# A change to a kernel

A Trainium2 kernel in raw Bass. Each change is traced through the code before it is run; then its result is given, and at the end why.

## The inputs

From the reference program:

~~~python
D_MODEL = 1024
BATCH = 1
SEQ = 256
DEPTH = 2
CHUNK = 64
N_META = 16
ROPE_THETA = 10000.0
EPS = 1e-6
A_HEADS = 4
A_DK = 128
A_DV = 128
A_CONV = 4
B_HEADS = 4
B_DH = 128
IDX_HEADS = 8
IDX_DIM = 64
TOPK_MAX = 256
TOPK_DIV = 4
Q_BLOCK = 64
D_FF = 2816
FFN_CONV = 3
A_WIDTH = A_HEADS * A_DV
B_WIDTH = B_HEADS * B_DH
IN_SPLITS = (A_HEADS * A_DK, A_HEADS * A_DK, A_WIDTH, A_WIDTH, A_HEADS, A_HEADS,
             B_WIDTH, B_DH, B_DH, IDX_HEADS * IDX_DIM, IDX_DIM, IDX_HEADS)
IN_COLS = sum(IN_SPLITS)
SPLIT_POINTS = tuple(int(c) for c in np.cumsum(IN_SPLITS)[:-1])
BLOCK = 128
A_HEADS_2 = 8
A_HEAD_DIM = 64
A_WIDTH_2 = A_HEADS_2 * A_HEAD_DIM
DILATED = ((128, 1), (512, 4), (2048, 16))
B_WIDTH_2 = D_MODEL - A_WIDTH_2
SCONV_WIDTH = 3
IN_SPLITS_2 = (A_WIDTH_2, A_WIDTH_2, A_WIDTH_2, B_WIDTH_2, B_WIDTH_2, B_WIDTH_2)
IN_WIDTH = sum(IN_SPLITS_2)
RET_HEADS = 4
RET_KDIM = D_MODEL // RET_HEADS
RET_VDIM = 2 * D_MODEL // RET_HEADS
RET_CHUNK = 128
def setup_inputs(seed=0):
    out = dict(first_inputs(seed))
    for name, value in second_inputs(seed + 1).items():
        if name != "x":
            out[name + "_2"] = value
    return out
def setup_inputs(seed=0):
    import zlib
    import numpy as np
    out = dict(_drawn_inputs(seed))
    spreads = {}
    factors = {'a_out_norm': 3.113,
     'q_norm': 5.896,
     'k_norm': 7.864,
     'even_q_gain_2': 8.0,
     'even_k_gain_2': 8.0,
     'odd_norm_2': 3.732,
     'ret_gn_gain_2': 7.271,
     'ffn_norm_2': 3.486}
    for name, (base, spread) in spreads.items():
        noise = np.random.default_rng([zlib.crc32(name.encode()), seed]).standard_normal(out[name].shape)
        drawn = base * np.exp(spread * noise) if base else spread * noise
        out[name] = __import__('jax').numpy.asarray(drawn.astype(out[name].dtype))
    for name, factor in factors.items():
        out[name] = (out[name] * factor).astype(out[name].dtype)
    return out
~~~

## The kernel

This version passes the check below. Parts that the changes do not touch are left out, as marked.

~~~python
import math
from contextlib import ExitStack
import numpy as np
import concourse.bass as bass
from concourse import mybir
F32 = mybir.dt.float32
F32R = mybir.dt.float32r
ACT = mybir.ActivationFunctionType
ALU = mybir.AluOpType
AX = mybir.AxisListType.X
ds = bass.ds
P = 128
# ... lines 13 to 65 left out
    put("cols", col)
    put("half", (p[:, None] // 64 == p[None, :] // 64))
    def angles(dim, n_tok):
        inv = (1.0 / (f(10000.0) ** (np.arange(0, dim, 2, dtype=f) / f(dim)))).astype(f)
        return (np.arange(n_tok, dtype=f)[:, None] * inv[None, :]).astype(f)
    for name, dim in (("a", P), ("i", IDX_DIM)):
        ang = angles(dim, T)
        rows = p % (dim // 2)
        put("cos_" + name, np.cos(ang).T[rows])
        sign = np.where(p % dim < dim // 2, -1.0, 1.0)
        put("sin_" + name, sign[:, None] * np.sin(ang).T[rows])
    for l in UPPER:
        s, c = p[:, None], p[None, :]
        put(f"level{l}", (s >> (l + 1) == c >> (l + 1)) & ((c >> l) % 2 == 1) & ((s >> l) % 2 == 0))
    put("upto", p[:, None] <= p[None, :])
    q = np.arange(SEQ).reshape(2, P).T
    limit = (q // CHUNK + 1) * CHUNK
    barred = np.where(np.arange(SEQ)[None, None, :] < limit[:, :, None], 0.0, INVALID)
    put("barred0", barred[:, 0, 0:P])
    put("barred1", barred[:, 1, :])
    first, first_at = np.concatenate(parts, 1), dict(at)
    parts.clear()
    at.clear()
    t, s = np.arange(SEQ)[:, None], np.arange(SEQ)[None, :]
    back = t - s
    count = sum(((back >= 0) & (back % d == 0) & (back // d <= w // d)).astype(f) for w, d in ((128, 1), (512, 4), (2048, 16)))
    put("count", count.reshape(2, P, SEQ).transpose(1, 0, 2))
    put("unseen", np.where(count > 0, 0.0, -BIG).reshape(2, P, SEQ).transpose(1, 0, 2))
    half = P
    inv = (f(10000.0) ** (-np.arange(half, dtype=f) / f(half))).astype(f)
    ang = (np.arange(SEQ, dtype=f)[:, None] * inv[None, :]).astype(f)
    put("cos_r", np.cos(ang).T)
    put("sin_r", np.sin(ang).T)
    for h in range(4):
        log_g = np.log1p(-(2.0 ** (-5.0 - h)))
        dec = np.where(back >= 0, np.exp(log_g * np.maximum(back, 0)), 0.0) * 256 ** -0.5
        dec = dec.T.reshape(2, P, SEQ)
        put(f"decay{h}", np.concatenate([dec[0], dec[1][:, P:]], 1))
    second = np.concatenate(parts, 1)
    return {"arrays": {"c1": first, "c2": second}, "places": (first_at, at, first.shape[1], second.shape[1])}
def plan_aux(jobs):
    place, used, q = {}, [0] * 4, 0
    for job in jobs:
        n, names = job[1:] if isinstance(job, tuple) else (1, [job])
        step = len(names) // 4
        for name in names:
            used[q % 4] += 1
            place[name] = (q % 4, used[q % 4], step)
            q += 1
        for b in range(4):
            used[b] += (n - 1) * step
    return place, used
class Own:
    def __init__(self, eng, sem):
        self.eng, self.sem, self.base, self.n = eng, sem, 0, 0
    def done(self, ins):
        ins.then_inc(self.sem, 1)
        self.n += 1
        return self.n
    def wait(self, n=None):
        self.eng.wait_ge(self.sem, self.base + (self.n if n is None else n))
JOBS = (
    ["ms1", "ssq", "ssk", "ta", "sik", "gc", "gb0", "gb1", "tv"]
    + ["kk0", "qk0", "kk1", "qk1"] + ["gb2", "kk2", "qk2"]
# ... lines 130 to 136 stand in the diff
PLACE, AUX_PER = plan_aux(JOBS)
IX_HEADS = (
    tuple(tuple(range(e, IDX_HEADS, 2)) for e in range(2)),
    tuple((4 * (e // 2) + e % 2, 4 * (e // 2) + e % 2 + 2) for e in range(4)),
)
JOBS2 = (
    ["ems"] + [f"eq{c}" for c in range(4)] + ["e00", "e01"] + [f"e1{e}" for e in range(4)] + [f"et0{g}" for g in range(2)]
    + [f"et1{g}{b}" for g in range(2) for b in range(2)] + ["ev0", "ev1", "emf", "oms"]
    + [f"os{h}" for h in range(4)] + [f"oo{h}{e}" for h in range(4) for e in range(2)]
    + [f"ow{h}" for h in range(4)] + ["omf"]
)
PLACE.update(plan_aux(JOBS2)[0])
PER = {
    "panel_in": 16 * M_LAYER, "whi": 4 * M_LAYER, "wlo": 4 * M_LAYER, "whi_used": 2 * M_LAYER, "panel_done": 2 * M_LAYER,
    "lin_read": R_LAYER, "ab_in": 16, "iab": 1,
    "sq": DC, "rstd": 2, "n": 2 * DC, "nh": DC, "nl": DC,
    "conv": 12, "silu": 3, "sq_heads": 2, "sq_att": 1, "sq_ik": 1, "rn": 2, "roots": 2, "stored_q": 16, "roots_q": 16, "stored_k": 16, "roots_k": 16, "qk_unit": 2, "att_unit": 3,
    "sp_in": 1, "sp_ln": 1, "gt": 2, "eg": 4, "dec": 3, "kdx": 1, "qe": 1,
    "rates_out": 3 * 16, "rates_in": 3 * 16, "rates_exp": 1, "rope_cos": 4, "rope_sin": 4, "swapped": 2 * 4 * 16, "keys_crossed": 2 * 16, "queries_crossed": 2 * 16, "rope": 4, "score": 6, "ml": 2 * len(UPPER), "mt_out": 3 * 16, "mt_in": 3 * 16, "solved": 1, "bt_out": 2 * 16, "b_out": 3 * 16, "x_back": 2 * 16, "a_back": 3 * 16,
    "nmx": 3, "soft": 2, "pn": 3, "ob_h": 3, "sqo": 3, "rno": 4, "oa": 4, "oa_h": 4, "oa_l": 4,
    "gates": 12, "y": 8, "yh": 4, "yl": 4,
    "tap": 2 * 11, "gate_silu": 2 * 11, "ah": 2 * 11, "al": 2 * 11,
    "act_own": 0, "dve_own": 0,
}
PER["act_own"] = 4
PER["dve_own"] = 158
SECOND = ("xh", "xl", "sqs", "xg", "xgs", "ufirst", "c2_in", "sq2", "rstd2", "n2", "nh2", "nl2", "raw2", "esq", "ern", "eunit", "enmx", "esoft", "epn", "eob_h", "egh", "econv",
          "eb_h", "eb_l", "oraw", "orot", "osc", "osq", "osum", "ovar", "ogate", "og_h", "og_l", "tap2", "silu2", "conv2", "ah2", "al2")
def bf(ap, axis, shape):
    return ap.unsqueeze(axis).to_broadcast(shape)
def build(nc, a, places, out):
    ctx = ExitStack()
    consts_at1, consts_at2, n1, n2 = places
    with ctx:
        sem = {name: ctx.enter_context(nc.semaphore(name)) for name in PER if name not in ("panel_in", "lin_read")}
        for name in ("ident_in", "gain_in", "x_in0", "x_in1", "x_in2", "x_in3", "ones_in", "tables_in", "rates_loaded", "zeroed", "blank", "scratch", "gains_in", "gains2_in", "par_in", "stored", "cleared", "pe_stood", "dve_stood", *SECOND):
            sem[name] = ctx.enter_context(nc.semaphore(name))
        panel_in = [ctx.enter_context(nc.semaphore(f"panel_in{i}")) for i in range(4)]
        lin_read = [ctx.enter_context(nc.semaphore(f"lin_read{i}")) for i in range(4)]
        aux_full = [ctx.enter_context(nc.semaphore(f"aux_full{i}")) for i in range(4)]
        aux_read = [ctx.enter_context(nc.semaphore(f"aux_read{i}")) for i in range(4)]
        lin = [ctx.enter_context(nc.psum_tensor(f"lin{i}", [P, 512], F32)) for i in range(4)]
        aux = [ctx.enter_context(nc.psum_tensor(f"aux{i}", [P, 512], F32)) for i in range(4)]
        base = nc.sbuf_usable_end - nc.sbuf_bytes_remaining
        base = (base + 63) // 64 * 64
        def tile(name, shape, at, dt=F32):
            size = 4 * int(np.prod(shape[1:]))
            assert at % 32 == 0 and at + size <= nc.sbuf_usable_end, (name, at + size - nc.sbuf_usable_end)
            return nc.alloc_sbuf_tensor_at(name, shape, dt, offset=at), (at + size + 31) // 32 * 32
        hT, o = tile("hT", [P, DC, T], base)
        nH, o = tile("nH", [P, DC, T], o, F32R)
        nL, o = tile("nL", [P, DC, T], o, F32R)
        stage, o = tile("stage", [P, 2, DC, PANEL], o)
        wH, o = tile("wH", [P, 2, DC, PANEL], o, F32R)
        wL, o = tile("wL", [P, 2, DC, PANEL], o, F32R)
        c1, o = tile("c1", [P, n1], o)
        par, o = tile("par", [P, 2 * DEPTH, 2 * P], o)
        rates, o = tile("rates", [P, DEPTH, 8], o)
        parL, o = tile("parL", [P, 2 * P + 8], o)
        o = (o + 63) // 64 * 64
        arena = o
        def const(name, n, parts=P):
            return c1[0:parts, consts_at1[name]:consts_at1[name] + n]
        ident, ones = const("ident", P), const("ones", P)
# ... lines 201 to 428 left out
        def multiply(pe, m, s, rnd, groups, width, start=True, stop=True, banks=lin, late=None, behind_first=False, rows_=P, between=None):
# ... lines 430 to 441 left out
            if between:
                between()
# ... lines 444 to 532 left out
        def _(sp):
# ... lines 534 to 550 left out
            def layer(l):
# ... lines 552 to 584 left out
                def gate(i, s):
                    load(sp, m0 + M_GATE + i, s, whole(w_gate, l, DC, i * 512 + s * PANEL))
# ... lines 587 to 602 left out
                gate(0, 0)
# ... lines 604 to 606 left out
                gate(0, 1)
# ... lines 608 to 622 left out
                gate(1, 0)
                gate(1, 1)
# ... lines 625 to 627 left out
                with sp.Fori(2, 4) as i:
                    for s in range(2):
                        gate(i, s)
# ... lines 631 to 738 left out
        def _(pe):
# ... lines 740 to 760 left out
            def layer(l):
# ... lines 762 to 815 left out
                def gate(i, slots=(0, 1), between=None):
                    for s in slots:
                        multiply(pe, m0 + M_GATE + i, s, r0 + R_GATE + i, halves(s, nH[:, :, ts], nL[:, :, ts]), w_ts, between=between)
# ... lines 819 to 859 left out
                                    t.then_inc(filled(f"ix{j}{e}"), 1)
                def below(level):
                    for b in (1, 2):
                        if level > UPPER[0]:
                            pe.wait_ge(*read(f"X{b}_{level - 1}", l))
                        else:
                            pe.wait_ge(sem["x_back"], at("x_back", l, 32))
                        pe.wait_ge(sem["ml"], at("ml", l, 2 * (level - UPPER[0]) + b))
                    name, last = f"Y_{level}", level == UPPER[-1]
                    ps = begin(name, l)
                    for h in range(4):
                        for b in (1, 2):
                            if last:
                                to, rows_ = ps[HALF:P, (4 * (b - 1) + h) * HALF:(4 * (b - 1) + h + 1) * HALF], slice(0, HALF)
                            else:
                                to, rows_ = ps[half_rows(b), h * HALF:(h + 1) * HALF], slice(0, P)
                            t = mm(to, ML[b][rows_, h, 0:HALF], first_halves(X[b], level)[rows_, h])
                    t.then_inc(filled(name), 1)
                    if last:
                        for b in (1, 2):
                            ps = begin(f"T{b}_{level}", l)
                            for h in range(4):
                                t = nc.tensor.transpose(ps[:, h * P:(h + 1) * P], X[b][:, h, :], ident)
                            t.then_inc(filled(f"T{b}_{level}"), 1)
                    elif level > UPPER[0]:
                        ps = begin(f"T_{level}", l)
                        for h in range(4):
                            for b in (1, 2):
                                for g in range(2):
                                    p0 = (b - 1) * HALF + 32 * g
                                    t = mm(ps[p0:p0 + 32, h * P:(h + 1) * P], X[b][:, h, 64 * g + 32:64 * g + 64], ident)
                        t.then_inc(filled(f"T_{level}"), 1)
                def joined(level):
                    pe.wait_ge(*read(f"Y_{level}", l))
                    if level < UPPER[-1]:
                        pe.wait_ge(*(read(f"T_{level}", l) if level > UPPER[0] else (sem["a_back"], at("a_back", l, 48))))
                        ps = [begin(f"X{b}_{level}", l) for b in (1, 2)]
                        for h in range(4):
                            for b in (1, 2):
                                t = mm(ps[b - 1][:, h * HALF:(h + 1) * HALF], late_rows[half_rows(b), h, :], Y[half_rows(b), 0, h, :])
                                if h == 3:
                                    t.then_inc(filled(f"X{b}_{level}"), 1)
                        return
                    for b in (1, 2):
                        pe.wait_ge(*read(f"T{b}_{level}", l))
                        ps = begin(f"A{b}", l)
                        for h in range(4):
                            t = mm(ps[0:HALF, h * HALF:(h + 1) * HALF], Y[HALF:P, b - 1, h, :], A[b][HALF:P, h, HALF:P])
                        t.then_inc(filled(f"A{b}"), 1)
                gate(0, [0])
                index_products(0)
                index_products(1)
                gate(0, [1])
                pe.wait_ge(sem["sq_att"], at("sq_att", l, 1))
                for h, name in enumerate([f"sbq{h}" for h in range(4)] + ["sbk"]):
                    mm(begin(name, l)[:, 0:T], ones, sq_att[:, h, :]).then_inc(filled(name), 1)
                below(4)
                for b in range(3):
                    n = TB[b][1]
                    for name, off in ((f"kt{b}", 4), (f"vt{b}", 8)):
                        ps = begin(name, l)
                        if off == 8 and b == 0:
                            pe.wait_ge(sem["silu"], at("silu", l, 3))
                        for h in range(4):
# ... lines 924 to 933 stand in the diff
                        ps = begin("s0", l)
                        for h in range(4):
                            t = mm(ps[0:META, h * META:(h + 1) * META], rawT[:, 16 + h, 0:META], bkr[:, 0:META])
                        t.then_inc(filled("s0"), 1)
                        return
                    for h in range(4):
                        name = f"s{'abcd'[h]}{j}"
                        mm(begin(name, l)[:, 0:KEYS[j]], rawT[:, 16 + h, tok(j)], bkr[:, 0:KEYS[j]]).then_inc(filled(name), 1)
                def state_seen(b):
                    pe.wait_ge(*read(f"dS{b - 1}", l))
                    ps = begin(f"kS{b}", l)
                    for h in range(4):
                        t = mm(ps[:, h * P:(h + 1) * P], cT[:, 4 + h, tok(b)], S[:, h, :])
                    t.then_inc(filled(f"kS{b}"), 1)
                def new_values(b):
                    n = TB[b][1]
                    rhs = R if b else vt[0:n, 0]
                    if b:
                        pe.wait_ge(*read(f"kS{b}", l))
                    pe.wait_ge(*(read(f"A{b}", l) if b else (sem["a_back"], at("a_back", l, 48))))
                    ps = begin(f"vn{b}", l)
                    if b == 0:
                        stand(pe, "pe_stood")
                    for h in range(4):
                        t = mm(ps[0:n, h * P:(h + 1) * P], A[b][:, h, :], rhs[:, h, :])
                    t.then_inc(filled(f"vn{b}"), 1)
                def delta_out(b):
                    n = TB[b][1]
                    pe.wait_ge(*read(f"vn{b}", l))
                    if b:
                        pe.wait_ge(sem["qe"], at("qe", l, 1))
                    ps = begin(f"o{b}", l)
                    for h in range(4):
                        if b:
                            mm(ps[:, h * n:(h + 1) * n], S[:, h, :], cT[:, h, tok(b)], True, False)
                        t = mm(ps[:, h * n:(h + 1) * n], vn[0:n, h, :], QD[b][:, h, :], b == 0, True)
                    t.then_inc(filled(f"o{b}"), 1)
                    if b < 2:
                        ps = begin(f"dS{b}", l)
                        for h in range(4):
                            t = mm(ps[:, h * P:(h + 1) * P], kd[0:n, b, h, :], vn[0:n, h, :])
                        t.then_inc(filled(f"dS{b}"), 1)
                def weights_turned(j):
                    pe.wait_ge(sem["pn"], at("pn", l, 1 + j))
                    if j == 0:
                        ps = begin("pt0", l)
                        stand(pe, "pe_stood")
                        for h in range(4):
                            t = nc.tensor.transpose(ps[0:META, h * META:(h + 1) * META], P0[:, h, :], ident[0:META, 0:META])
                        t.then_inc(filled("pt0"), 1)
                        return
                    for b in range(j + 1):
                        name = f"pt{b}_{j}"
                        ps = begin(name, l)
                        for h in range(4):
                            t = nc.tensor.transpose(ps[0:TB[b][1], h * P:(h + 1) * P], Pm[:, h, tok(b)], ident)
                        t.then_inc(filled(name), 1)
                def weighted_values(j, parts=None):
                    parts = parts or tuple(range(j + 1))
                    ps = bank(f"pv{j}") if parts[0] else begin(f"pv{j}", l)
                    if j == 0:
                        pe.wait_ge(*read("pt0", l))
                        mm(ps[:, 0:4 * META], vtok[0:META, 0, :], PT[0:META, 0, 0:4 * META]).then_inc(filled("pv0"), 1)
                        return
                    for b in parts:
                        n = TB[b][1]
                        pe.wait_ge(*read(f"pt{b}_{j}", l))
# ... lines 1001 to 1016 stand in the diff
                scores(2)
                delta_out(1)
                weighted_values(1)
                state_seen(2)
                weights_turned(2)
                new_values(2)
                weighted_values(2, (0,))
                delta_out(2)
                weighted_values(2, (1, 2))
                pe.wait_ge(sem["sqo"], at("sqo", l, 3))
                def squares_of(heads):
                    for h in heads:
                        mm(begin(f"so{h}", l)[:, 0:T], ones, sqo[:, h, :]).then_inc(filled(f"so{h}"), 1)
                squares_of((0, 1))
                gate(3, [1], between=lambda: squares_of((2, 3)))
                pe.wait_ge(*read("pv2", l))
                stand(pe, "pe_stood")
                with pe.Fori(0, 2) as i:
                    for s in range(2):
                        if s:
                            for b in range(4):
                                begin(f"br{b}", l, i)
                        multiply(pe, m0 + M_BRANCH + i, s, r0 + R_BRANCH + i,
                                 [(2 - 2 * br + c, slice(c * P, c * P + P), [(4 * br + k, oH[:, 4 * br + k, ts], oL[:, 4 * br + k, ts]) for k in range(4)])
                                  for br in (1, 0) for c in range(2)], w_ts, banks=[bank(f"br{b}") for b in range(4)] if s else lin,
                                 late=(2, (sem["oa_l"], at("oa_l", l, 4))))
                    for b in range(4):
                        pe.sem_inc(filled(f"br{b}"), 1)
                multiply_first(pe, m0 + M_OUT, r0 + R_OUT, halves(0, nH[:, :, ts], nL[:, :, ts]), w_ts,
                               lambda pair: (sem["yh"], at("yh", l, pair + 1)), lambda pair: (sem["yl"], at("yl", l, pair + 1)), at_once=True)
                multiply(pe, m0 + M_OUT, 1, r0 + R_OUT, halves(1, nH[:, :, ts], nL[:, :, ts]), w_ts, behind_first=True)
                for s in range(2):
                    multiply(pe, m0 + M_OUT + 1, s, r0 + R_OUT + 1, halves(s, nH[:, :, ts], nL[:, :, ts]), w_ts)
                multiply_raw(pe, m0 + M_UP, r0 + R_UP, halves(0, xH[:, :, ts], xL[:, :, ts]), w_ts, 2 * l + 1, lambda: mean_square("ms2", l, 2, ts))
                multiply(pe, m0 + M_UP, 1, r0 + R_UP, halves(1, xH[:, :, us], xL[:, :, us]), w_us, behind_first=True)
                multiply_second(pe, m0 + M_UP + 1, r0 + R_UP + 1, halves(0, nH[:, :, ts], nL[:, :, ts]), w_ts,
                                lambda pair: (sem["nh"], at("nh", l, pair + 5)), lambda pair: (sem["nl"], at("nl", l, pair + 5)))
                multiply(pe, m0 + M_UP + 1, 1, r0 + R_UP + 1, halves(1, nH[:, :, us], nL[:, :, us]), w_us)
                with pe.Fori(2, 11) as i:
                    for s, (cols, w) in enumerate(((ts, w_ts), (us, w_us))):
                        multiply(pe, m0 + M_UP + i, s, r0 + R_UP + i, halves(s, nH[:, :, cols], nL[:, :, cols]), w)
                with pe.Fori(0, 2) as i:
                    for p in range(6):
                        k0, n = DOWN_K[p % 3]
                        pe.wait_ge(sem["al"], at("al", l, k0 + n))
                        multiply(pe, m0 + M_DOWN + 3 * i + p // 2, p % 2, r0 + R_DOWN + i,
                                 [(2 * (p // 3) + c, slice(c * P, c * P + P), [(k, aH[:, k0 + k, 0:w_us], aL[:, k0 + k, 0:w_us]) for k in range(n)])
                                  for c in range(2)], w_us, start=p % 3 == 0, stop=p % 3 == 2)
            for l in range(DEPTH):
                layer(l)
            L = DEPTH
            def multiply_tok(m, s, rnd):
                pe.wait_ge(sem["whi"], 4 * m + 2 * s + 2)
                for j in range(2):
                    pe.wait_ge(lin_read[2 * s + j], rnd)
                    to, rows_ = lin[2 * s + j][:, 0:PANEL], slice(j * P, j * P + P)
                    for k in range(DC):
                        mm(to, nH[:, k, rows_], wH[:, s, k, :], k == 0, False)
                        t = mm(to, nL[:, k, rows_], wH[:, s, k, :], False, False)
                t.then_inc(sem["whi_used"], 1)
                pe.wait_ge(sem["wlo"], 4 * m + 2 * s + 6)
                for j in range(2):
                    for k in range(DC):
                        t = mm(lin[2 * s + j][:, 0:PANEL], nH[:, k, j * P:j * P + P], wL[:, s, k, :], False, k == DC - 1)
# ... lines 1081 to 1231 left out
        def _(act):
# ... lines 1233 to 1271 left out
            def layer(l):
# ... lines 1273 to 1386 left out
                def gate(i):
                    x = rawT[:, 4 * i:4 * i + 4, ts]
                    for b in range(4):
                        act.wait_ge(lin_read[b], r0 + R_GATE + i + 1)
                    f(x, x, Exp, scale=-1.0).then_inc(sem["gates"], 1)
                    act.wait_ge(sem["gates"], at("gates", l, 3 * i + 1))
                    f(x, x, Ln, bias=one_col).then_inc(sem["gates"], 1)
                    act.wait_ge(sem["gates"], at("gates", l, 3 * i + 2))
                    f(x, x, Exp, scale=-1.0).then_inc(sem["gates"], 1)
# ... lines 1396 to 1405 left out
                def below(level):
                    if level < UPPER[-1]:
                        inverse_read(f"Y_{level}", Y[:, 0])
                        if level > UPPER[0]:
                            inverse_read(f"T_{level}", late_rows)
                        return
                    name = f"Y_{level}"
                    act.wait_ge(*full(name, l))
                    f(Y[HALF:P], bank(name)[HALF:P, :].rearrange("p (b h c) -> p b h c", b=2, h=4), Copy).then_inc(emptied(name), 1)
                    for b in (1, 2):
                        inverse_read(f"T{b}_{level}", A[b])
# ... lines 1417 to 1427 left out
                below(4)
# ... lines 1429 to 1433 left out
                below(5)
                gate(0)
                gate_hi(1, [1])
                below(6)
                def new_values(b):
                    n = TB[b][1]
                    act.wait_ge(*full(f"vn{b}", l))
                    f(vn[0:n], bank(f"vn{b}")[0:n, :].rearrange("p (h d) -> p h d", h=4), Copy).then_inc(emptied(f"vn{b}"), 1)
                def delta_out(b):
                    act.wait_ge(sem["qe"], at("qe", l, 1))
                    act.wait_ge(*full(f"o{b}", l))
                    ps = bank(f"o{b}")[:, 0:4 * TB[b][1]].rearrange("p (h c) -> p h c", h=4)
                    f(sqo[:, :, tok(b)], ps, Square).then_inc(sem["sqo"], 1)
                    f(oA[:, :, tok(b)], ps, Copy).then_inc(emptied(f"o{b}"), 1)
# ... lines 1448 to 1454 left out
                def weights_turned(j):
                    for b in range(j + 1):
                        n, w = TB[b][1], 4 * TB[j][1]
                        name = f"pt{b}_{j}" if j else "pt0"
                        act.wait_ge(*full(name, l))
                        f(PT[0:n, b, 0:w], bank(name)[0:n, 0:w], Copy).then_inc(emptied(name), 1)
# ... lines 1461 to 1463 left out
                new_values(0)
                softmax(0)
                gate_hi(2, [0])
                delta_out(0)
                gate(1)
                gate_hi(2, [1])
                weights_turned(0)
                softmax(1)
                new_values(1)
                weighted_values(0)
                weights_turned(1)
                gate(2)
                softmax(2)
                delta_out(1)
                weighted_values(1)
                gate_hi(3, [0])
                weights_turned(2)
                new_values(2)
                delta_out(2)
# ... lines 1483 to 1494 left out
                gate(3)
# ... lines 1496 to 1726 left out
        def _(dve):
# ... lines 1728 to 1759 left out
            def layer(l):
# ... lines 1761 to 1930 left out
                def joined(level):
                    for b in (1, 2):
                        name, x = f"X{b}_{level}", first_halves(X[b], level)
                        dve.wait_ge(*full(name, l))
                        v.tensor_tensor(x, x, bank(name)[:, 0:4 * HALF].rearrange("p (h g n) -> p h g n", h=4, n=1 << level), ALU.subtract).then_inc(emptied(name), 1)
# ... lines 1936 to 1985 left out
                joined(4)
# ... lines 1987 to 1995 left out
                masked(6)
                split_lo(dve, m0 + M_GATE + 2, 0)
                joined(5)
                added(3, queries, tmp4[:, :, :])
                take_eight(1)
                gate_lo(1, [1])
                take_eight(2)
                split_lo(dve, m0 + M_GATE + 2, 1)
                def greatest(j):
                    n = P if j else META
                    if j:
                        own.wait()
                        for h in range(4):
                            name = f"s{'abcd'[h]}{j}"
                            dve.wait_ge(*full(name, l))
                            v.tensor_tensor(Pm[:, h, 0:KEYS[j]], bank(name)[:, 0:KEYS[j]], bias[:, j - 1, 0:KEYS[j]], ALU.add).then_inc(emptied(name), 1)
                        dve.wait_ge(*read(f"sd{j}", l))
                        own.done(v.tensor_reduce(mx[:, j, :], Pm[:, :, 0:KEYS[j]], AX, ALU.max))
                    else:
                        dve.wait_ge(*full("s0", l))
                        own.done(v.tensor_reduce(mx[0:META, 0, :], bank("s0")[0:META, 0:4 * META].rearrange("p (h k) -> p h k", h=4), AX, ALU.max))
                    own.wait()
                    v.tensor_scalar(nmx[0:n, j, :], mx[0:n, j, :], -(P ** -0.5), None, ALU.mult).then_inc(sem["nmx"], 1)
                def inverse_ready(b):
                    dve.wait_ge(*full(f"A{b}", l))
                    x = A[b][0:HALF, :, HALF:P]
                    v.tensor_tensor(x, x, bank(f"A{b}")[0:HALF, 0:4 * HALF].rearrange("p (h c) -> p h c", h=4), ALU.subtract).then_inc(emptied(f"A{b}"), 1)
                def biased():
                    take_eight(2)
                    own.wait()
                    for j in range(2):
                        own.done(v.tensor_scalar(bias[:, j, META:KEYS[j + 1]], work[:, j, 0:(j + 1) * P], 0.5 * (INVALID + TAKEN), -BIG, ALU.is_gt, ALU.mult))
                def normed(j):
                    n, x = (P, Pm[:, :, 0:KEYS[j]]) if j else (META, P0[:, :, :])
                    if j:
                        dve.wait_ge(sem["soft"], at("soft", l, j))
                    else:
                        dve.wait_ge(*read("s0", l))
                    own.done(v.reciprocal(rsm[0:n, j, :], sm[0:n, j, :]))
                    own.wait()
                    v.tensor_tensor(x, x, bf(rsm[0:n, j, :], 2, [n, 4, KEYS[j]]), ALU.mult).then_inc(sem["pn"], 1)
                def out_lo(j):
                    dve.wait_ge(sem["ob_h"], at("ob_h", l, 1 + j))
                    v.tensor_tensor(oL[:, 4:8, tok(j)], bank(f"pv{j}")[:, 0:4 * TB[j][1]].rearrange("p (h c) -> p h c", h=4),
                                    oH[:, 4:8, tok(j)].bitcast(F32), ALU.subtract).then_inc(emptied(f"pv{j}"), 1)
                def state(b):
                    ps = bank(f"dS{b}")
                    dve.wait_ge(*full(f"dS{b}", l))
                    if b == 0:
                        v.tensor_copy(S[:, :, :], ps[:, :].rearrange("p (h d) -> p h d", h=4)).then_inc(emptied("dS0"), 1)
                        return
                    for h in range(4):
                        ins = v.scalar_tensor_tensor(S[:, h, :], S[:, h, :], sdec[:, b, h:h + 1], ps[:, h * P:(h + 1) * P], ALU.mult, ALU.add)
                    ins.then_inc(emptied(f"dS{b}"), 1)
                def unseen_values(b):
                    ps = bank(f"kS{b}")
                    dve.wait_ge(*full(f"kS{b}", l))
                    for h in range(4):
                        ins = v.scalar_tensor_tensor(R[:, h, :], ps[:, h * P:(h + 1) * P], egt[:, b, h:h + 1], vt[:, b, h, :], ALU.mult, ALU.add)
                    ins.then_inc(emptied(f"kS{b}"), 1)
                def gated(b):
                    dve.wait_ge(*read(f"o{b}", l))
                    own.done(v.scalar_tensor_tensor(zT[:, :, tok(b)], oA[:, :, tok(b)], pc(K_ANORM), zT[:, :, tok(b)], ALU.mult, ALU.mult))
                v.tensor_tensor(cT[:, 0:4, :], cT[:, 0:4, :], eg[:, :, :], ALU.mult).then_inc(sem["qe"], 1)
                greatest(0)
                biased()
                state(0)
                greatest(1)
                normed(0)
                gate_lo(2, [0])
                inverse_ready(1)
                inverse_ready(2)
                unseen_values(1)
                split_lo(dve, m0 + M_GATE + 3, 0)
                gate_lo(2, [1])
                normed(1)
                out_lo(0)
                gate_lo(3, [0])
                greatest(2)
                gated(0)
                state(1)
                normed(2)
                out_lo(1)
                unseen_values(2)
                gated(1)
                gated(2)
                out_lo(2)
                split_lo(dve, m0 + M_GATE + 3, 1)
                own.wait()
                for two in ((0, 1), (2, 3)):
                    for h in two:
                        dve.wait_ge(sem["rno"], at("rno", l, h + 1))
                        v.tensor_tensor(zT[:, h, :], zT[:, h, :], rno[:, h, :], ALU.mult).then_inc(sem["oa"], 1)
                    for h in two:
                        dve.wait_ge(sem["oa_h"], at("oa_h", l, h + 1))
                        v.tensor_tensor(oL[:, h, :], zT[:, h, :], oH[:, h, :].bitcast(F32), ALU.subtract).then_inc(sem["oa_l"], 1)
                gate_lo(3, [1])
                dve.wait_ge(sem["wlo"], 4 * (m0 + M_BRANCH) + 4)
                for s in range(2):
                    split_lo(dve, m0 + M_BRANCH, s)
                dve.wait_ge(sem["gates"], at("gates", l, 12))
                stand(dve, "dve_stood")
                with dve.Fori(0, 2) as i:
                    for s in range(2):
                        dve.wait_ge(sem["panel_done"], 2 * (m0 + M_BRANCH + i) + s + 3)
                        banks = [bank(f"br{b}") if s else lin[b] for b in range(4)]
                        free = [emptied(f"br{b}") if s else lin_read[b] for b in range(4)]
                        for c in range(2):
                            q = 4 * i + 2 * s + c
                            v.tensor_tensor(yT[:, ds(q, 1), ts], banks[2 + c][:, 0:w_ts].unsqueeze(1), rawT[:, ds(q, 1), ts], ALU.mult).then_inc(free[2 + c], 1)
                            v.tensor_tensor(ytmp[:, c, ts].unsqueeze(1), banks[c][:, 0:w_ts].unsqueeze(1), rawT[:, ds(8 + q, 1), ts], ALU.mult).then_inc(free[c], 1)
                        for c in range(2):
                            q = 4 * i + 2 * s + c
                            dve.wait_ge(*(read(f"br{c}", l, i) if s else (lin_read[c], r0 + R_BRANCH + i + 1)))
                            v.tensor_tensor(yT[:, ds(q, 1), ts], yT[:, ds(q, 1), ts], ytmp[:, c, ts].unsqueeze(1), ALU.add).then_inc(sem["y"], 1)
                        split_lo(dve, m0 + M_BRANCH + i + 1, s)
                        two = ds(4 * i + 2 * s, 2)
                        dve.wait_ge(sem["yh"], at("yh", l, 2 * i + s + 1))
                        v.tensor_tensor(nL[:, two, ts], yT[:, two, ts], nH[:, two, ts].bitcast(F32), ALU.subtract).then_inc(sem["yl"], 1)
                with dve.Fori(0, 2) as i:
                    for s in range(2):
                        dve.wait_ge(sem["panel_done"], 2 * (m0 + M_OUT + i) + s + 3)
                        for c in range(2):
                            x = hT[:, ds(4 * i + 2 * s + c, 1), ts]
                            v.tensor_tensor(x, x, lin[2 * s + c][:, 0:w_ts].unsqueeze(1), ALU.add).then_inc(lin_read[2 * s + c], 1)
                        split_lo(dve, m0 + M_OUT + i + 1, s)
                        for c in range(2):
                            dve.wait_ge(lin_read[2 * s + c], r0 + R_OUT + i + 1)
                        raw_lo(xL[:, :, ts], xH[:, :, ts], ts, 4 * (2 * l + 1) + 2 * i + s + 1, par[:, l, :], K_NORM2, 4 * i + 2 * s)
                def gate_scaled():
                    dve.wait_ge(sem["panel_done"], 2 * (m0 + M_UP) + 3)
                    for c in range(2):
                        v.tensor_tensor(xg[:, c, 0:w_ts], lin[c][:, 0:w_ts], rs[:, ts], ALU.mult).then_inc(lin_read[c], 1)
                norm(l, 2, K_NORM2, ts, gate_scaled)
                dve.wait_ge(sem["panel_done"], 2 * (m0 + M_UP) + 4)
                for c in range(2):
                    v.tensor_tensor(av[:, c, 0:w_us], lin[2 + c][:, 0:w_us], rs[:, us], ALU.mult).then_inc(lin_read[2 + c], 1)
                n0 = own.n
                def up(i, first):
# ... lines 2135 to 2514 left out
~~~

## The check

Each version is built for the chip and then run in the instruction-level simulator with its race detector on. The run must end, and the outputs must be finite and agree with the reference within bounds. A version can fail by a data race, a semaphore race, a deadlock, NaN or inf, wrong values, a read of memory that it has not written, or a refusal by the build. The simulator fills memory that was never written with NaN and refuses most reads of bytes that still belong to an earlier tile.

## Change 1, to the kernel above

~~~diff
--- before.py
+++ after.py
@@ -130,7 +130,7 @@
     + [f"ix0{e}" for e in range(2)] + [f"ix1{e}" for e in range(4)]
     + [f"sbq{h}" for h in range(4)] + ["sbk"] + ["Y_4"] + [x for b in range(3) for x in (f"kt{b}", f"vt{b}")]
     + ["X1_4", "X2_4", "Y_5", "T_5", "X1_5", "X2_5", "Y_6", "T1_6", "T2_6", "vn0", "s0"]
-    + ["o0", "dS0"] + [f"s{h}1" for h in "abcd"] + ["A1", "A2", "kS1", "pt0", "vn1", "pv0"] + [f"pt{b}_1" for b in range(2)]
+    + ["o0", "dS0", "A1", "A2"] + [f"s{h}1" for h in "abcd"] + ["kS1", "pt0", "vn1", "pv0"] + [f"pt{b}_1" for b in range(2)]
     + [f"s{h}2" for h in "abcd"] + ["o1", "dS1", "pv1", "kS2"] + [f"pt{b}_2" for b in range(3)] + ["vn2", "pv2", "o2"]
     + [f"so{h}" for h in range(4)] + [("loop", 2, [f"br{b}" for b in range(4)])] + ["ms2"]
 )
@@ -924,10 +924,8 @@
                             t = nc.tensor.transpose(ps[0:n, h * P:(h + 1) * P], cT[:, off + h, tok(b)], ident)
                         t.then_inc(filled(name), 1)
                 joined(4)
-                gate(1, [0])
-                below(5)
-                gate(1, [1])
-                joined(5)
+                gate(1, [0], between=lambda: below(5))
+                gate(1, [1], between=lambda: joined(5))
                 def scores(j):
                     if j == 0:
                         pe.wait_ge(sem["rope"], at("rope", l, 4))
@@ -1001,16 +999,18 @@
                         t = mm(ps[:, :], vtok[0:n, b, :], PT[0:n, b, :], b == 0, b == j)
                     if parts[-1] == j:
                         t.then_inc(filled(f"pv{j}"), 1)
-                gate(2, [0])
-                below(6)
-                new_values(0)
-                scores(0)
-                gate(2, [1], between=lambda: delta_out(0))
+                def last_level():
+                    below(6)
+                    new_values(0)
+                def first_state():
+                    scores(0)
+                    delta_out(0)
+                gate(2, [0], between=last_level)
+                gate(2, [1], between=first_state)
+                joined(6)
                 scores(1)
-                joined(6)
                 state_seen(1)
-                weights_turned(0)
-                gate(3, [0])
+                gate(3, [0], between=lambda: weights_turned(0))
                 new_values(1)
                 weighted_values(0)
                 weights_turned(1)
~~~

### Trace

1. The hunks, in order.
 - `JOBS`: `"A1", "A2"` move ahead of the four `s{h}1` jobs. This shifts PSUM banks `aux0..3` and the `aux_full`/`aux_read` counts for those six names.
 - PE after `joined(4)`: `below(5)` and `joined(5)` move inside `gate(1, [0])` and `gate(1, [1])` through `between`. Jobs involved: `Y_5`, `T_5`, `X1_5`, `X2_5`.
 - PE: `below(6)` and `new_values(0)` go inside `gate(2, [0])`. `scores(0)` and `delta_out(0)` go inside `gate(2, [1])`. `joined(6)` now precedes `scores(1)`, and `weights_turned(0)` goes inside `gate(3, [0])`.
 - ACT, DVE and DMA code is unaltered.

2. Does PE open the jobs in table order? The new PE sequence is:
 - `below(6)`: Y_6, T1_6, T2_6
 - `new_values(0)`: vn0
 - `scores(0)`: s0
 - `delta_out(0)`: o0, dS0
 - `joined(6)`: A1, A2
 - `scores(1)`: sa1, sb1, sc1, sd1
 - `state_seen(1)`: kS1
 - `weights_turned(0)`: pt0
 - then vn1, pv0

 The edited `JOBS` reads vn0, s0, o0, dS0, A1, A2, sa1..sd1, kS1, pt0, vn1, pv0. The two agree, so PE's side is consistent.

3. Banks and counts. `plan_aux` gives `(q % 4, used, step)`. Indices by hand:
 - ms1..tv are 0-8, kk0..qk1 are 9-12, and gb2, kk2, qk2 are 13-15.
 - ix jobs are 16-21, sbq0..sbk are 22-26, and Y_4 is 27.
 - kt/vt are 28-33, X1_4 is 34, X2_4 is 35, Y_5 is 36, T_5 is 37, X1_5 is 38 and X2_5 is 39.
 - Y_6 is 40, T1_6 is 41, T2_6 is 42, vn0 is 43 and s0 is 44.

 New: o0 45 (bank 1), dS0 46 (bank 2), A1 47 (bank 3, use 12), A2 48 (bank 0, use 13), sa1 49 (bank 1), sb1 50 (bank 2), sc1 51 (bank 3, use 13), sd1 52 (bank 0, use 14).
 Old: sa1 47 (bank 3), sb1 48 (bank 0), sc1 49 (bank 1), sd1 50 (bank 2), A1 51 (bank 3), A2 52 (bank 0).
 From kS1 (53) onward the places are the same as before.

4. Can `below(5)` inside `gate(1, [0])` block? It needs `read("X1_4")` and `read("X2_4")`, which DVE gives in `joined(4)`: `.then_inc(emptied(name), 1)`. PE issued those products in its own `joined(4)` before the gate. After that DVE reaches `split_lo(dve, m0 + M_GATE + 2, 0)`. That needs slot 0 of gate 1 to be finished, and the between part has no dependence on it. The DVE lines between `joined(4)` and `masked(6)` are left out. No cycle shows.

5. Can `joined(5)` inside `gate(1, [1])` block? It waits `read("Y_5")` and `read("T_5")`, both from ACT `below(5)`. ACT runs that before `gate(0)` and before `gate_hi(1, [1])`. DVE's `joined(5)` comes before `gate_lo(1, [1])`. Both engines serve the inner jobs before they need the gate's result.

6. `last_level` inside `gate(2, [0])`. `below(6)` needs X1_5 and X2_5 read by DVE `joined(5)`, already issued, and `ml`, whose `masked(6)` precedes that. `new_values(0)` opens vn0 on bank 3, whose previous job X2_5 (39) has been read. Its other operand wait is `a_back`, unchanged. ACT runs `below(6)` and `new_values(0)` before `gate_hi(2, [0])`, so the order is compatible.

7. `first_state` inside `gate(2, [1])`. s0 (bank 0) follows Y_6, o0 (bank 1) follows T1_6 and dS0 (bank 2) follows T2_6. ACT empties all three in `below(6)`. `delta_out(0)` waits `read("vn0")`, given by ACT `new_values(0)`. DVE then runs `greatest(0)`, `biased()` and `state(0)`; the last waits `full("dS0")`, which comes from inside the gate before its low part. This closes without a cycle.

8. `joined(6)` on PE. It waits for Y_6, T1_6 and T2_6 to be read, which holds. A1 opens on bank 3 after vn0, which ACT has read. A2 opens on bank 0 after s0. `normed(0)` waits `read("s0")` and `greatest(0)` does not increment it, so the release of s0 belongs to ACT's `softmax(0)`, whose body is left out. ACT calls `softmax(0)` right after `new_values(0)`, and its `nmx` comes from `greatest(0)`, already past. Both A1 and A2 get filled.

9. `scores(1)` on PE: `mm(begin(name, l)[:, 0:KEYS[j]], ...)` for sa1, sb1, sc1, sd1.
 - sa1: bank 1, held by o0, which ACT `delta_out(0)` empties after `gate_hi(2, [0])`. PE finished that gate earlier, so it proceeds.
 - sb1: bank 2, held by dS0, which DVE `state(0)` empties. It proceeds.
 - sc1: bank 3, held by A1. Who empties A1? Only DVE `inverse_ready(1)`: `.then_inc(emptied(f"A{b}"), 1)`.

10. Where is DVE then? Its order is `state(0)`, `greatest(1)`, `normed(0)`, `gate_lo(2, [0])`, `inverse_ready(1)`, `inverse_ready(2)`. Inside `greatest(1)` the loop over h does `dve.wait_ge(*full(name, l))` for sa1, sb1, sc1, sd1. At h = 2 it waits for sc1, use 13 of bank 3. PE cannot fill sc1 until A1, use 12 of bank 3, has been read. DVE reads A1 only after `greatest(1)` has ended. PE waits on DVE, and DVE waits on PE.

11. Does something let PE pass? The body of `begin` is left out, but banks rotate through four physical tensors and the only release is the per-bank `aux_read` count. The calls `begin(f"br{b}", l, i)` and every `.then_inc(emptied(...))` fit a wait for the bank's previous user. If `begin` did not wait, sc1 would overwrite unread A1 in bank 3. ACT cannot help, since no ACT line shown reads A1. The Trainium skill on PSUM states that the VectorE queue is strict FIFO, so `inverse_ready(1)` cannot overtake the blocked wait.

12. Was this cycle present before? Old A1 (51, bank 3) followed sa1 (47), and old A2 (52, bank 0) followed sb1 (48). Both are emptied inside `greatest(1)`, and DVE reads A1 later. The old order matched DVE's; the new one inverts it. sd1 behind A2 on bank 0 has the same cycle.

13. Remaining place: `weights_turned(0)` inside `gate(3, [0])` waits `pn` from `normed(0)`. It comes after the stuck point and is never reached. Operand shapes, partitions and dtypes are unaltered, so no build rule is newly touched.

14. Weighing. The moves into `between` are compatible with the ACT and DVE orders. The swap of A1/A2 with the score jobs is not, because DVE was left reading scores first. In layer 0, on every schedule, PE stops at `begin("sc1")` and DVE at `full("sc1")`. A forecast of deadlock follows; a race is a remote alternative, only if the unseen `begin` does not wait.

Verdict before the run: it deadlocks (chance of passing: 3 in 100).

### Result

The version deadlocked.

~~~text
DeadlockException: Deadlock detected!
simulate(): machine quiescent with 38 timeline(s) still parked — deadlock:
  core 0 I-10990: parked on SemWait { wait: SyncWait { sync_type: semaphore, id: 235, ant_name: Some("aux_full2"), wait_mode: sem_ge_imm, wait_value: Some(14), wait_reg: None }, receive_overhead_ns: 8 }
  core 0 I-14393: parked on SemWait { wait: SyncWait { sync_type: semaphore, id: 236, ant_name: Some("aux_full3"), wait_mode: sem_ge_imm, wait_value: Some(13), wait_reg: None }, receive_overhead_ns: 7 }
[cut]
~~~

## Trying a fix

Steps 9 and 10: `aux_full3` at 13 is `sc1`, where `greatest(1)` waits. `aux_full2` at 14 is `pt0`, awaited by ACT's `weights_turned(0)`. The list is cut. A repair must empty `A1` and `A2` before `greatest(1)`; moving DVE's calls keeps the new order.

~~~diff
--- before.py
+++ after.py
@@ -2061,9 +2061,9 @@
                 biased()
                 state(0)
+                inverse_ready(1)
+                inverse_ready(2)
                 greatest(1)
                 normed(0)
                 gate_lo(2, [0])
-                inverse_ready(1)
-                inverse_ready(2)
                 unseen_values(1)
                 split_lo(dve, m0 + M_GATE + 3, 0)
~~~

DVE empties banks 3 and 0 before it waits for scores, so `sc1` and `sd1` can open. `joined(6)` needs only earlier ACT and DVE work, and `inverse_ready` adds nothing to the `own` count. `normed(0)` now waits on `read("s0")` after later releases of bank 0, but those are ordered behind it. The main risk is `weights_turned(0)` inside `gate(3, [0])`, which the stall hid and which rests on left-out `gate_hi` lines. A pass is likely. Chance of passing: 85 in 100.

The patched version passed the check.

The pass confirms that the inverted order was the whole fault and that `weights_turned(0)` inside `gate(3, [0])` runs through, a point that the forecast had guessed from left-out lines; the patched version was not run on a chip. The patch cures the fault and keeps the change, but `greatest(1)` now stands behind both reads. "A repair must empty `A1` and `A2` before `greatest(1)`" is too strong: emptying each inside its loop, before `sc1` and `sd1`, would serve.

## Why change 1 failed

A job in a shared bank can open only after its predecessor there is emptied, so the draining engine must not wait for the successor first. The rule comes from the code's bank rotation and in-order waits. The earlier table put A1 behind sa1 and A2 behind sb1, as DVE reads them. A chip would be harmed too (not run): the Trainium skill's page on debugging hangs lists unsatisfiable waits as a usual cause.

The trace in hindsight. The forecast was right, by the true cause; steps 9 and 10 decided it. One detail is false: step 1 says that the banks shift for all six names, but A1 and A2 keep banks 3 and 0, as step 3 itself lists, and only their counts change. Nor do the counts shift for all six: sb1 and sc1 change banks but stay at use 13. The verdict does not rest on it. The left-out body of `begin` was inferred in step 11; the deadlock settles that PE does not simply overwrite A1. Steps 4, 5, 7 and 8 also leaned on left-out bodies, such as `split_lo`, `gate_hi`, `inverse_read` and `softmax`. The pass of the patched version shows that none of the moves into `between` blocks. The same cycle on bank 0, through A2 and sd1, is gone there too, since both reads moved.

To carry over. When jobs that rotate through a few PSUM banks are reordered on the producing engine, list for each new bank predecessor the engine line that empties it, and check that this line does not come after a wait, on that engine or on one that it depends on, for the successor or for anything that the producing engine issues after it.
